# A change to a kernel

A Trainium2 kernel in raw Bass. Each change is traced through the code before it is run; then its result is given, and at the end why.

## The inputs

From the reference program:

~~~python
D_MODEL = 2048
BATCH = 1
SEQ = 256
DEPTH = 1
N_META = 16
CHUNK = 64
NORM_EPS = 1e-6
NEG_BIG = -1e30
F_FLOOR = 1e-12
BRANCH_WIDTH = 1024
N_BRANCH = 3
A_HEADS = 8
A_DK = 128
A_DV = BRANCH_WIDTH // A_HEADS
B_HEADS = 4
B_DQK = 128
B_DV = BRANCH_WIDTH // B_HEADS
B_CONV = 4
C_HEADS = 16
C_DH = BRANCH_WIDTH // C_HEADS
C_DECAY_RANK = 64
C_ICLR_RANK = 64
C_LN_EPS = 64e-5
SPLITS = (
    A_HEADS * A_DK, A_HEADS * A_DK, BRANCH_WIDTH, BRANCH_WIDTH,
    B_HEADS * B_DQK, B_HEADS * B_DQK, BRANCH_WIDTH, BRANCH_WIDTH,
    B_HEADS, B_HEADS, BRANCH_WIDTH,
    BRANCH_WIDTH, BRANCH_WIDTH, BRANCH_WIDTH, C_DECAY_RANK, C_ICLR_RANK,
    BRANCH_WIDTH,
    D_MODEL, D_MODEL, D_MODEL,
)
N_IN = sum(SPLITS)
C_SHIFT_WIDTH = 3 * BRANCH_WIDTH + C_DECAY_RANK + C_ICLR_RANK
_first_inputs = first_inputs
_narrow_inputs = first_inputs
DEPTH_2 = 2
D_MIX = 2 * D_MODEL
EPS = 1e-6
POOL_WIDTH = D_MIX // 4
POOL_WINDOWS = (2, 4, 8, 16)
POOL_GROUP = POOL_WIDTH // 4
def setup_inputs(seed=0):
    out = dict(first_inputs(seed))
    for name, value in second_inputs(seed + 1).items():
        if name != "x":
            out[name + "_2"] = value
    return out
def setup_inputs(seed=0):
    import zlib
    import numpy as np
    out = dict(_drawn_inputs(seed))
    spreads = {}
    factors = {'meta_tokens_2': 8.0,
     'pre_norm_w_2': 6.095,
     'post_norm_w_2': 8.0,
     'pool_scale_2': 8.0,
     'conv_b_2': 64.0,
     'dt_bias_2': 4.188,
     'a_log_2': 15.417,
     'd_skip_2': 64.0,
     'ssd_norm_w_2': 64.0}
    for name, (base, spread) in spreads.items():
        noise = np.random.default_rng([zlib.crc32(name.encode()), seed]).standard_normal(out[name].shape)
        drawn = base * np.exp(spread * noise) if base else spread * noise
        out[name] = jnp.asarray(drawn.astype(out[name].dtype))
    for name, factor in factors.items():
        out[name] = (out[name] * factor).astype(out[name].dtype)
    return out
~~~

## The kernel

This version passes the check below. Parts that the changes do not touch are left out, as marked.

~~~python
from contextlib import ExitStack
import numpy as np
import concourse.bass as bass
from concourse import mybir
ALU = mybir.AluOpType
ACT = mybir.ActivationFunctionType
F32 = mybir.dt.float32
U8 = mybir.dt.uint8
AX_X = mybir.AxisListType.X
P = 128
D = 2048
KT = D // P
SEQ, META = 256, 16
T = SEQ + META
# ... lines 15 to 18 left out
EPS = 1e-6
C_LN_EPS = 64e-5
B_HEADS = 4
# ... lines 22 to 35 left out
def shape_constants():
    eye = np.eye(P, dtype=np.float32)
    ones = np.ones((P, P), np.float32)
    blk = np.kron(np.eye(2, dtype=np.float32), np.ones((64, 64), np.float32))
# ... lines 40 to 52 left out
    floats = np.concatenate([eye, ones, blk, reset, small, causal, pick, inverse], axis=1)
# ... lines 54 to 56 left out
for _n, _w in (("eye", P), ("ones", P), ("blk", P), ("reset", T), ("small", N_SMALL * C), ("causal", P),
# ... lines 58 to 81 left out
lb_in lb_exp tok_ready hg_exp hg_in hg_m ml_act ml_in ml_pe rk_act rk_in rk_pe rk_tok rk_free ups_in exp_in exp_used conv_in sq_in sq_done sq_sum meta2_in p2_in pw_in rope_in ssd_done act_pe score_ready score_masked top_ready keep_ready relu_ready relu_used b2_act b2_in b2_pe out_ready out_done
""".split()
def rope_tables():
    out = []
    for d in (128, 64):
# ... lines 87 to 90 left out
        cos, sin = np.ones((d, T), np.float32), np.zeros((d, T), np.float32)
# ... lines 92 to 106 left out
    def go(self, k=1):
        self.n += k
        return self.n
# ... lines 110 to 115 left out
def build(nc, ins, out):
# ... lines 117 to 119 left out
    with ctx:
# ... lines 121 to 138 left out
        eye, ones, blk64, reset = const("eye"), const("ones"), const("blk"), const("reset")
# ... lines 140 to 151 left out
        def real(a):
            return a[:, :, META:T]
        S = {name: sem(name) for name in NAMES}
# ... lines 155 to 157 left out
        work_full, work_free = S["work_full"], S["work_free"]
# ... lines 159 to 174 left out
        def wbank(n):
            return bank[2 + (n - 1) % 4]
# ... lines 177 to 208 left out
        def section_pe(pe, n, rhs, first=0):
            at = [u.go(n) - n for u in uses["pe"]]
            t0 = tiles["pe"].go(8 * n) - 8 * n
            with pe.Fori(0, n) as i:
                for s in range(SLOTS):
                    pe.wait_ge(w_loaded[s], i * 16 + 16 * (at[s] + 1))
                    for j in range(2):
                        pe.wait_ge(proj_free, i * 8 + (t0 + 2 * s + j + 1))
                        for k in range(KT):
                            mm = pe.matmul(bank[j][:, first:T], ring[:, s, k, j * P:(j + 1) * P], rhs[:, k, first:T],
# ... lines 219 to 254 left out
        def section_act(act, n, dst, function=ACT.Copy, scale=1.0, first=0):
            t0 = tiles["act"].go(8 * n) - 8 * n
            with act.Fori(0, n) as i:
                for j in range(8):
                    act.wait_ge(proj_full, i * 8 + (t0 + j + 1))
                    act.activation(dst[:, bass.ds(i * 8 + j, 1), first:T], bank[j % 2][:, first:T].unsqueeze(1), function,
                                   scale=scale).then_inc(proj_free, 1)
# ... lines 262 to 264 left out
        def norm_bank(act):
            u = norm_uses[count["act"]["norms"].go() - 1]
            act.wait_ge(work_full, u)
            return wbank(u)
        def rms_root_act(act, first=0):
            row = sm[:, first:T]
            act.preload_act_table(ACT.Ln)
            act.activation(row, norm_bank(act)[:, first:T], ACT.Ln, bias=eps[:, 0:1]).then_inc(work_free, 1)
            act.drain()
            act.activation(row, row, ACT.Exp, scale=-0.5).then_inc(S["rms_rstd"], 1)
# ... lines 275 to 277 left out
        def gate_products(pe, n):
            for _ in range(n):
                at = gates["pe"].go() - 1
                t, k = at // KT % KT, at % KT
                s, j = t // 2 % (2 if at >= 2 * KT * KT else SLOTS), t % 2
                if k == 0:
                    if j == 0:
                        pe.wait_ge(w_loaded[s], 16 * uses["pe"][s].go())
                    pe.wait_ge(proj_free, tiles["pe"].go())
                mm = pe.matmul(bank[j][:, META:T], ring[:, s, k, j * P:(j + 1) * P], xnT[:, k, META:T],
                               start=(k == 0), stop=(k == KT - 1))
                if k == KT - 1:
                    mm.then_inc(proj_full, 1)
        def gates_pe(pe, n):
            gate_products(pe, n * KT)
        def gates_act(act, n):
            for _ in range(n):
# ... lines 295 to 298 left out
                act.activation(hT[:, t % KT, META:T], bank[t % 2][:, META:T], ACT.Exp, scale=-1.0).then_inc(proj_free, 1)
# ... lines 300 to 337 left out
        def sums_pe(pe, src, n, weights, per=1, first=0):
            for h in range(n):
                u = work["pe"].go()
                pe.wait_ge(work_free, u)
                for j in range(per):
                    mm = pe.matmul(wbank(u)[:, first:T], weights, src[:, per * h + j, first:T],
                                   start=(j == 0), stop=(j == per - 1))
                mm.then_inc(work_full, 1)
        def silu_times(v, y, tmp, z, exps, count):
            v.wait_ge(exps, count)
            y, tmp, z = real(y), real(tmp), real(z)
# ... lines 349 to 374 left out
        def hgrn_act(act):
# ... lines 376 to 382 left out
            act.activation(real(g[4]), real(q), ACT.Exp, scale=-1.0).then_inc(S["hg_exp"], 1)
            section_act(act, 1, f)
            act.drain()
            act.activation(flat(g[5]), flat(f), ACT.Exp, scale=-1.0).then_inc(S["hg_exp"], 1)
            section_act(act, 1, g[2])
            act.wait_ge(S["hg_in"], 1)
            act.activation(flat(g[4]), flat(f), ACT.Exp).then_inc(S["hg_exp"], 1)
            act.activation(flat(g[5]), flat(g[5]), ACT.Ln).then_inc(S["hg_exp"], 1)
            section_act(act, 1, g[3], first=META)
            act.drain()
            act.activation(real(g[6]), real(g[3]), ACT.Exp, scale=-1.0).then_inc(S["hg_exp"], 1)
# ... lines 394 to 404 left out
            for n, m in enumerate(ENDS + [None]):
# ... lines 406 to 412 left out
                act.activation(me, se, ACT.Exp)
                act.activation(mo, po, ACT.Exp).then_inc(S["hg_exp"], 1)
                gates_act(act, 1)
            work["act"].go(8)
            for h in range(8):
                u = work["act"].go()
                act.wait_ge(work_full, u)
                act.activation(g[4][:, h, META:T], wbank(u)[:, META:T], ACT.Copy).then_inc(work_free, 1)
            act.drain()
            act.activation(real(g[5]), real(g[4]), ACT.Square).then_inc(S["hg_exp"], 1)
            gates_act(act, KT - 5 - len(ENDS) - 2)
            work["act"].go(8)
            act.preload_act_table(ACT.Ln)
            act.wait_ge(S["hg_in"], len(ENDS) + 3)
            act.activation(real(g[2]), real(g[2]), ACT.Ln)
            act.drain()
            for part in (slice(0, 2), slice(2, W8)):
                act.activation(real(g[2])[:, part], real(g[2])[:, part], ACT.Exp, scale=-0.5).then_inc(S["hg_exp"], 1)
# ... lines 431 to 439 left out
        def hgrn_pe(pe):
# ... lines 441 to 452 left out
            for n, m in enumerate([0] + ENDS + [None]):
                pe.wait_ge(S["hg_m"], n + 1)
                kk, qq = (g[1], g[0]) if m == 0 else (g[2], g[2])
                for h in range(8):
                    u = work["pe"].go()
                    pe.wait_ge(work_free, u)
                    b = wbank(u)
# ... lines 460 to 478 left out
            for h in range(8):
                u = work["pe"].go()
                pe.wait_ge(work_free, u)
                b, c = wbank(u), slice(h * P, (h + 1) * P)
# ... lines 483 to 485 left out
            gate_products(pe, 12)
            pe.wait_ge(work_free, work["pe"].n + 4)
            pe.wait_ge(S["hg_exp"], 6 + len(ENDS) + 1)
            sums_pe(pe, g[5], 8, ones, first=META)
            gate_products(pe, (KT - 5 - len(ENDS) - 1) * KT - 12)
        def hgrn_dve(v):
# ... lines 492 to 506 left out
            plus_one_inverse(v, real(g[4]))
            v.scalar_tensor_tensor(real(q), real(q), P ** -0.5, real(g[4]), ALU.mult, ALU.mult)
# ... lines 509 to 532 left out
            plus_one_inverse(v, real(g[6]))
            v.tensor_tensor(real(g[6]), real(g[6]), real(g[3]), ALU.mult)
            def scores(n, m):
                for h in range(8):
                    u = work["dve"].go()
                    v.wait_ge(work_full, u)
                    b = wbank(u)
# ... lines 540 to 572 left out
            for h in range(8):
                u = work["dve"].go()
                v.wait_ge(work_full, u)
                v.tensor_scalar(g[2][:, h, META:T], wbank(u)[:, META:T], 1.0 / P, EPS, ALU.mult, ALU.add).then_inc(work_free, 1)
            v.drain()
            v.nop().then_inc(S["hg_in"], 1)
            y = real(g[4])
            v.tensor_tensor(y, y, across(vec("hgrn_norm_g"), width=SEQ), ALU.mult)
            v.drain()
            v.tensor_tensor(y, y, real(g[6]), ALU.mult)
            v.drain()
            for h in range(8):
                if h in (0, 2):
                    v.wait_ge(E, 6 + len(ENDS) + 2 + h // 2)
                v.tensor_tensor(y[:, h], y[:, h], real(g[2])[:, h], ALU.mult).then_inc(S["y_tile"], 1)
            v.drain()
            v.nop().then_inc(S["y_ready"], 1)
        def to_tokens_pe(pe, src):
            for i, (t0, n) in enumerate(TT):
                for half in range(2):
                    u = turns["pe"].go()
                    pe.wait_ge(turn_free, u)
                    for j in range(4):
                        mm = pe.transpose(tbank(u)[0:n, j * P:(j + 1) * P], src[:, 4 * half + j, t0:t0 + n], eye)
                    mm.then_inc(turn_full, 1)
        def to_tokens_act(act):
            for i, (t0, n) in enumerate(TT):
                for half in range(2):
                    u = turns["act"].go()
                    act.wait_ge(turn_full, u)
                    act.activation(tok3[0:n, i, 512 * half:512 * half + 512], tbank(u)[0:n, :], ACT.Copy)\
                       .then_inc(turn_free, 1)
            act.drain()
            act.nop().then_inc(S["tok_ready"], 1)
        ROWS = wk[0:4]
        IG, FG, LF, TMP, B_, GMAX, ONE = range(7)
        E_AT = [(0, 0), (272, 128), (416, 256)]
        E_END = 432
        gcol = sm[:, 308:320].rearrange("p (i h) -> p i h", i=3)
        mlsc = [flat(g[0])[:, E_END * i:E_END * (i + 1)] for i in range(2)]
        mlm = [flat(g[0])[:, 864 + T * i:864 + T * (i + 1)] for i in range(2)]
        mld = flat(g[0])[:, 1408:1408 + T]
        ml = {e: {s: Turn() for s in ("act", "in", "pe")} for e in ("act", "pe", "dve")}
        def one_hot(rows, c):
            return eye[0:rows, c:c + 1].to_broadcast([rows, P])
        def mlstm_gates_pe(pe):
            pe.wait_ge(w_loaded[1], 16 * uses["pe"][1].go(2))
            pe.wait_ge(proj_free, tiles["pe"].go(2) - 1)
            for k in range(KT):
                mm = pe.matmul(bank[0][0:36, 0:T], ring[:, 1, k, 0:36], xnT[:, k, :], start=(k == 0), stop=(k == KT - 1))
            mm.then_inc(proj_full, 2)
        def mlstm_pe(pe):
            c = ml["pe"]
            evicted = tiles["pe"].n + 2
            gates_pe(pe, 2)
            pe.wait_ge(proj_free, evicted)
            pe.wait_ge(br_free, 4 * NM + 2)
            to_tokens_pe(pe, g[1])
            gates_pe(pe, 1)
            pe.wait_ge(S["ml_pe"], c["pe"].go(2))
            u = work["pe"].go()
            pe.wait_ge(work_free, u)
            for i, (t0, n) in enumerate(TT):
                mm = pe.transpose(wbank(u)[0:n, 4 * i:4 * i + 4], ROWS[:, IG, t0:t0 + n], eye[0:4, 0:4])
            mm.then_inc(work_full, 1)
            gates_pe(pe, 3)
            pe.wait_ge(S["tok_ready"], 2)
            for h in range(B_HEADS):
                for row in (GMAX, B_):
                    u = work["pe"].go()
                    pe.wait_ge(work_free, u)
                    pe.matmul(wbank(u)[:, 0:T], one_hot(4, h), ROWS[:, row, :], start=True, stop=True)\
                      .then_inc(work_full, 1)
                u = work["pe"].go()
                pe.wait_ge(work_free, u)
                for (at, t0), (_, n) in zip(E_AT, TT):
                    mm = pe.matmul(wbank(u)[0:n, at:at + T - t0], g[5][:, 4 + h, t0:t0 + n], g[5][:, h, t0:T],
                                   start=True, stop=True)
                mm.then_inc(work_full, 1)
                gates_pe(pe, 1)
                pe.wait_ge(S["ml_pe"], c["pe"].go())
                sc = mlsc[h % 2]
                for out_tile in range(3):
                    u = work["pe"].go()
                    pe.wait_ge(work_free, u)
                    for i, (t0, n) in enumerate(TT):
                        v0, at = h * 256 + out_tile * P, E_AT[i][0]
                        lhsT = ones[0:n, :] if out_tile == 2 else tok3[0:n, i, v0:v0 + P]
                        mm = pe.matmul(wbank(u)[:, t0:T], lhsT, sc[0:n, at:at + T - t0], start=(i == 0), stop=(i == 2))
                    mm.then_inc(work_full, 1)
# ... lines 663 to 673 stand in the diff
            section_act(act, 1, g[2], ACT.Exp, -1.0, META)
            act.wait_ge(S["ml_in"], c["in"].go())
            act.activation(flat(g[4]), flat(g[5]), ACT.Exp, scale=-1.0).then_inc(S["ml_act"], 1)
            act.wait_ge(proj_full, tiles["act"].go(2))
            act.activation(ROWS[:, IG, :], bank[0][0:4, 0:T], ACT.Copy)
            act.activation(ROWS[:, FG, :], bank[0][32:36, 0:T], ACT.Copy).then_inc(proj_free, 2)
            section_act(act, 1, g[3], first=META)
            act.wait_ge(S["ml_in"], c["in"].go())
            act.activation(ROWS[:, TMP, :], ROWS[:, TMP, :], ACT.Exp, scale=-1.0)
            act.drain()
            act.activation(ROWS[:, TMP, :], ROWS[:, TMP, :], ACT.Ln, bias=1.0).then_inc(S["ml_act"], 1)
            act.activation(real(g[6]), real(g[3]), ACT.Exp, scale=-1.0).then_inc(S["ml_act"], 1)
            gates_act(act, 2)
            to_tokens_act(act)
            gates_act(act, 4)
            for h in range(B_HEADS):
                act.wait_ge(S["ml_in"], c["in"].go())
                sc = mlsc[h % 2]
                act.activation(sc[:, 0:416], sc[:, 0:416], ACT.Exp, scale=-1.0)
                act.activation(sc[0:16, 416:E_END], sc[0:16, 416:E_END], ACT.Exp, scale=-1.0)
                act.activation(mlm[h % 2], mlm[h % 2], ACT.Exp, scale=-1.0)
                act.drain()
                act.nop().then_inc(S["ml_act"], 1)
                gates_act(act, 2)
            act.wait_ge(S["ml_in"], c["in"].go())
            act.activation(flat(g[5]), flat(g[4]), ACT.Square).then_inc(S["ml_act"], 1)
            gates_act(act, 1)
            act.preload_act_table(ACT.Ln)
            act.wait_ge(S["ml_in"], c["in"].go())
            act.activation(g[0][:, 0:4], g[0][:, 0:4], ACT.Ln)
            act.drain()
            act.activation(g[0][:, 0:4], g[0][:, 0:4], ACT.Exp, scale=-0.5).then_inc(S["ml_act"], 1)
            gates_act(act, 1)
        def mlstm_dve(v):
            c = ml["dve"]
            t0 = tiles["dve"].go(34) - 34
            v.wait_ge(proj_free, t0 + 8 + 2)
            cw = PVC["mlstm_conv"]
            with v.Fori(0, W8) as j:
                src, dst = g[0][:, bass.ds(j, 1), :], g[5][:, bass.ds(j, 1), :]
                v.tensor_scalar(dst, src, pv[:, bass.ds(j + (cw + 24), 1)], None, ALU.mult)
                for d in range(1, 4):
                    v.drain()
                    v.scalar_tensor_tensor(dst[:, :, d:T], src[:, :, 0:T - d], pv[:, bass.ds(j + (cw + 8 * (3 - d)), 1)],
                                           dst[:, :, d:T], ALU.mult, ALU.add)
            v.drain()
            v.nop().then_inc(S["ml_in"], 1)
            v.wait_ge(S["ml_act"], 1)
            plus_one_inverse(v, flat(g[4]))
            v.scalar_tensor_tensor(g[5][:, 0:4], g[5][:, 0:4], P ** -0.5, g[4][:, 0:4], ALU.mult, ALU.mult)
            v.tensor_tensor(g[5][:, 4:8], g[5][:, 4:8], g[4][:, 4:8], ALU.mult)
            v.drain()
            v.nop().then_inc(S["ml_pe"], 1)
            plus_one_inverse(v, real(g[2]))
            v.wait_ge(proj_free, t0 + 26 + 2)
            v.wait_ge(S["bias_in"], 32)
            v.memset(ROWS[:, ONE, :], 1.0)
            v.tensor_scalar(ROWS[:, FG, :], ROWS[:, FG, :], sm[0:4, 305:306], None, ALU.add)
            v.tensor_scalar(ROWS[:, IG, :], ROWS[:, IG, :], sm[0:4, 304:305], None, ALU.add)
            v.drain()
            v.tensor_scalar(ROWS[:, LF, :], ROWS[:, FG, :], 0.0, None, ALU.min)
            v.scalar_tensor_tensor(ROWS[:, TMP, :], ROWS[:, FG, :], -1.0, ROWS[:, FG, :], ALU.mult, ALU.max)
            v.drain()
            v.nop().then_inc(S["ml_in"], 1)
            v.wait_ge(S["ml_act"], 2)
            v.tensor_tensor(ROWS[:, LF, :], ROWS[:, LF, :], ROWS[:, TMP, :], ALU.subtract)
            v.drain()
            v.tensor_tensor_scan(ROWS[:, B_, :], ROWS[:, ONE, :], ROWS[:, LF, :], 0.0, ALU.mult, ALU.add)
            v.drain()
            v.tensor_tensor(ROWS[:, IG, :], ROWS[:, IG, :], ROWS[:, B_, :], ALU.subtract)
            v.drain()
            v.tensor_tensor_scan(ROWS[:, GMAX, :], ROWS[:, IG, :], ROWS[:, IG, :], 0.0, ALU.max, ALU.max)
            v.drain()
            v.tensor_tensor(ROWS[:, B_, :], ROWS[:, B_, :], ROWS[:, GMAX, :], ALU.add)
            v.drain()
            v.nop().then_inc(S["ml_pe"], 1)
            v.wait_ge(S["ml_act"], 3)
            plus_one_inverse(v, real(g[6]))
            v.tensor_tensor(real(g[6]), real(g[6]), real(g[3]), ALU.mult)
            u = work["dve"].go()
            v.wait_ge(work_full, u)
            v.tensor_copy(gcol[0:16, 2, :], wbank(u)[0:16, 8:12])
            v.tensor_copy(gcol[:, 0:2, :], wbank(u)[:, 0:8].rearrange("p (i h) -> p i h", i=2)).then_inc(work_free, 1)
            v.drain()
            for h in range(B_HEADS):
                sc, mt = mlsc[h % 2], mlm[h % 2]
                u = work["dve"].go()
                v.wait_ge(work_full, u)
                for i, (t0_, n) in enumerate(TT):
                    at = E_AT[i][0]
                    ins_ = v.tensor_scalar(sc[0:n, at:at + T - t0_], wbank(u)[0:n, t0_:T], gcol[0:n, i, h:h + 1], 0.0,
                                           ALU.subtract, ALU.max)
                ins_.then_inc(work_free, 1)
                u = work["dve"].go()
                v.wait_ge(work_full, u)
                v.tensor_copy(mt, wbank(u)[:, 0:T]).then_inc(work_free, 1)
                v.drain()
                v.nop().then_inc(S["ml_in"], 1)
                u = work["dve"].go()
                v.wait_ge(work_full, u)
                v.wait_ge(S["ml_act"], 4 + h)
                v.tensor_tensor(sc[0:16, 416:E_END], wbank(u)[0:16, 416:E_END], sc[0:16, 416:E_END], ALU.mult)
                v.tensor_tensor(sc[:, 0:416], wbank(u)[:, 0:416], sc[:, 0:416], ALU.mult).then_inc(work_free, 1)
                v.drain()
                for (at, _), (_, n) in zip(E_AT, TT):
                    v.tensor_tensor(sc[0:n, at:at + n], sc[0:n, at:at + n], causal[0:n, 0:n], ALU.mult)
                v.drain()
                v.nop().then_inc(S["ml_pe"], 1)
                un = work["dve"].go(3) - 2
                v.wait_ge(work_full, un + 2)
                v.scalar_tensor_tensor(mld, wbank(un + 2)[:, 0:T], -1.0, mt, ALU.mult, ALU.max)
                v.drain()
                v.tensor_tensor(mld, wbank(un + 2)[:, 0:T], mld, ALU.max)
                v.drain()
                v.reciprocal(mld, mld)
                v.drain()
                for j in range(2):
# ... lines 791 to 796 stand in the diff
                v.wait_ge(work_full, u)
                v.scalar_tensor_tensor(g[4][:, 2 * h:2 * h + 2, :], wbank(u)[:, 0:T].unsqueeze(1).to_broadcast([P, 2, T]),
# ... lines 799 to 804 stand in the diff
            v.tensor_tensor(gate, gate, across(vec("mlstm_norm_g"), width=SEQ), ALU.mult)
            v.drain()
# ... lines 807 to 813 stand in the diff
            y = real(g[4])
            v.tensor_tensor(y, y, gate, ALU.mult)
            v.drain()
            v.wait_ge(S["ml_act"], n + 1)
            for h in range(B_HEADS):
                y2 = y[:, 2 * h:2 * h + 2]
                v.tensor_tensor(y2, y2, g[0][:, h:h + 1, META:T].to_broadcast([P, 2, SEQ]), ALU.mult).then_inc(S["y_tile"], 2)
            v.drain()
            v.nop().then_inc(S["y_ready"], 1)
        wa = tok[:, 1536:1536 + T]
        ups = tok[:, 2048:3072]
        tmp8 = tok[:, 0:W8 * T].rearrange("p (a t) -> p a t", t=T)
        dots = sm[0:16, 0:T]
        chunk_decay = sm[:, 320:352].rearrange("p (a c) -> p a c", c=NC)
        rk = {e: {s: Turn() for s in ("act", "in", "pe", "tok")} for e in ("act", "pe", "dve")}
        def blocks(a):
            return a.rearrange("p (n t) -> p n t", t=C)
        by_b, by_k = (ring[:, s].rearrange("p k c -> p (k c)").rearrange("p (j c w t) -> p j c w t", j=W8, c=NC, w=2)
                      for s in (2, 3))
        inv = flat(g[4])[:, 0:2048].rearrange("p (j c t) -> p j c t", j=W8, c=NC)
        invT = tok[:, 0:2048].rearrange("p (j c t) -> p j c t", j=W8, c=NC)
        turned_y = [blocks(tok[:, 2048 + 512 * i:2560 + 512 * i]) for i in range(2)]
        rhs_sb, u_sb = turned_y
        v_tok = flat(wk)[:, 0:2048].rearrange("p (j c t) -> p j c t", j=W8, c=NC)
        k_tok, b_tok = (a[:, :, 0:256].rearrange("p j (c t) -> p j c t", c=NC) for a in (g[1], g[5]))
        first = flat(hT[:, 4:KT])
        wide_x = first[:, 0:1024].rearrange("p (x j n) -> p x j n", x=4, j=W8)
        ltM, lakM, invM, invTM, vM, rhsM, uM = (blocks(first[:, 1024 + 2 * C * i:1024 + 2 * C * (i + 1)]) for i in range(7))
        wideT = first[:, 2048:2560].rearrange("p (x g n) -> p x g n", x=2, g=2)
        stateM = blocks(first[:, 2720:2720 + 512])
        def state(c):
            return stateM if c == 0 else by_b[:, :, c, 1, :]
        def span(c):
            return slice(META + C * c, META + C * (c + 1))
        def rmask(i, n):
            return small[:, i, :].unsqueeze(1).to_broadcast([P, n, C])
        STEPS = [(m, q) for m in RLEV[1:] for q in range(5 if m < META else 4)]
        def step_blocks(q):
            if q == 4:
                return [(i, ltM[:, i, :], invM[:, i, :], invTM[:, i, :]) for i in range(2)]
            return [(NC * i + c, by_b[:, 2 * q + i, c, 1, :], inv[:, 2 * q + i, c, :], invT[:, 2 * q + i, c, :])
                    for i in range(2) for c in range(NC)]
        def step_invs(q):
            if q == 4:
                return 2, invM, invTM
            return 8, blocks(flat(g[4])[:, 512 * q:512 * q + 512]), blocks(tok[:, 512 * q:512 * q + 512])
        def rwkv_low_rank_pe(pe):
            pe.wait_ge(w_loaded[1], 16 * uses["pe"][1].go())
            t = tiles["pe"].go(2) - 1
            pe.wait_ge(proj_free, t)
            for k in range(KT):
                mm = pe.matmul(bank[0][:, 0:T], ring[:, 1, k, 0:P], xnT[:, k, :], start=(k == 0), stop=(k == KT - 1))
            mm.then_inc(proj_full, 2)
        def rwkv_up_pe(pe):
            pe.wait_ge(S["ups_in"], 32)
            pe.wait_ge(S["rk_act"], rk["pe"]["act"].go())
            for j in range(W8):
                for part in (0, 64):
                    u = work["pe"].go()
                    pe.wait_ge(work_free, u)
                    pe.matmul(wbank(u)[:, 0:T], ups[part:part + 64, j * P:(j + 1) * P], wa[part:part + 64, :],
                              start=True, stop=True).then_inc(work_full, 1)
        def rwkv_norms_pe(pe):
            pe.wait_ge(S["rk_act"], rk["pe"]["act"].go(3))
            sums_pe(pe, g[3], W8, blk64)
        def rwkv_dots_pe(pe):
            pe.wait_ge(S["rk_pe"], rk["pe"]["pe"].go())
            u = work["pe"].go()
            pe.wait_ge(work_free, u)
            for j in range(W8):
                mm = pe.matmul(wbank(u)[0:16, 0:T], pick[:, 14 - 2 * j:30 - 2 * j], wk[:, j, :],
                               start=(j == 0), stop=(j == W8 - 1))
            mm.then_inc(work_full, 1)
        FILL = [64, 8, 16, 16, 64]
        def rwkv_pe(pe):
            def use():
                u = work["pe"].go()
                pe.wait_ge(work_free, u)
                return wbank(u)
            def turn():
# ... lines 894 to 919 left out
            gate_products(pe, FILL[0])
# ... lines 921 to 1001 left out
            for c in range(NC):
                b = use()
                pairs(b, by_k[:, :, c, 1, :], v_tok[:, :, c, :], True, False)
                gate_products(pe, FILL[1])
# ... lines 1006 to 1010 left out
                gate_products(pe, FILL[1])
# ... lines 1012 to 1016 left out
                gate_products(pe, FILL[1])
# ... lines 1018 to 1025 left out
            gate_products(pe, FILL[2])
            rk["pe"]["act"].n = 8
            head_sums(g[4])
            gate_products(pe, FILL[3])
            head_sums(g[5])
            gate_products(pe, FILL[4])
        def rwkv_act(act):
            def wait():
                act.wait_ge(S["rk_in"], rk["act"]["in"].go())
            def fn(dst, src, f, scale=1.0):
                act.activation(dst, src, f, scale=scale).then_inc(S["rk_act"], 1)
# ... lines 1037 to 1042 left out
            fn(flat(g[4]), flat(g[4]), ACT.Exp, -1.0)
            fn(flat(g[5]), flat(g[5]), ACT.Exp, -1.0)
# ... lines 1045 to 1048 left out
            fn(flat(g[4]), flat(g[4]), ACT.Exp)
# ... lines 1050 to 1053 left out
            fn(flat(g[4]), flat(tmp8), ACT.Exp)
            wait()
            fn(flat(g[4]), flat(tmp8), ACT.Exp, -1.0)
            wait()
            for j in range(W8):
                act.wait_ge(proj_full, tiles["act"].go())
                act.activation(g[3][:, j, META:T], bank[j % 2][:, META:T], ACT.Copy)
                act.activation(wk[:, j, META:T], bank[j % 2][:, META:T], ACT.Exp, scale=-1.0).then_inc(proj_free, 1)
# ... lines 1062 to 1090 left out
            fn(real(g[5]), real(g[4]), ACT.Square)
            gates(FILL[3])
            wait()
            act.activation(real(g[6]), real(g[6]), ACT.Ln)
            act.drain()
            fn(real(g[6]), real(g[6]), ACT.Exp, -0.5)
            gates(FILL[4])
        def rwkv_dve(v):
            def full():
                u = work["dve"].go()
                v.wait_ge(work_full, u)
                return wbank(u)
# ... lines 1103 to 1173 left out
            v.memset(first[:, 0:1024], 0.0)
# ... lines 1175 to 1276 left out
            v.tensor_tensor(real(g[4]), real(g[4]), real(g[3]), ALU.mult)
# ... lines 1278 to 1281 left out
        def block_end_pe(pe):
# ... lines 1283 to 1287 left out
            for name in ("meta", "own", "both"):
                pe.wait_ge(work_free, work["pe"].go())
                banks[name] = wbank(work["pe"].n)
                if name == "meta":
                    norm_uses.append(work["pe"].n)
            for t in range(KT):
# ... lines 1294 to 1317 left out
                if t == 8:
                    pe.wait_ge(S["meta_sq"], 1)
                    for k in range(KT):
                        mm = pe.matmul(banks["meta"][:, 0:META], ones, squares1[:, k, 0:META], start=(k == 0), stop=(k == KT - 1))
                    mm.then_inc(work_full, 1)
            def step(k):
# ... lines 1324 to 1328 left out
                for name, acc in (("own", acc_own), ("both", acc_both)):
                    pe.matmul(banks[name][:, META:T], ones, acc[:, META:T], start=True, stop=False)
                pe.wait_ge(S["rms_sq"], count["pe"]["rms_sq"].go(KT))
                for name, weights in (("own", ones), ("both", gf2[:, KT - 1:KT].to_broadcast([P, P]))):
# ... lines 1333 to 1336 left out
        def block_end_act(act):
# ... lines 1338 to 1341 left out
            for t in range(KT):
                act.wait_ge(proj_full, tiles["act"].go())
                act.activation(squares1[:, t, META:T], bank[t % 2][:, META:T], ACT.Square, scale=SQ).then_inc(S["rms_sq"], 1)
                act.activation(hT[:, t, META:T], bank[t % 2][:, META:T], ACT.Copy).then_inc(proj_free, 1)
                if t == 4:
                    b = turned()[:, 0:KT * META].rearrange("p (k t) -> p k t", t=META)
                    act.activation(squares1[:, :, 0:META], b, ACT.Square, scale=SQ).then_inc(S["meta_sq"], 1)
# ... lines 1349 to 1352 left out
                if t == 8:
                    row = sm[:, 0:META]
                    act.activation(row, norm_bank(act)[:, 0:META], ACT.Ln, bias=eps[:, 0:1]).then_inc(work_free, 1)
                    act.drain()
                    act.activation(row, row, ACT.Exp, scale=-0.5).then_inc(S["rms_rstd"], 1)
                if t == 5:
                    act.wait_ge(S["rows_in"], 1)
                if t >= 5:
                    act.drain()
                    for k in range(raw.n, min(raw.n + 2, t + 1)):
                        raw.go()
                        act.activation(xnT[:, k, META:T], hT[:, k, META:T], ACT.Copy, scale=gpre[:, k:k + 1])\
                           .then_inc(S["raw_in"], 1)
            act.preload_act_table(ACT.Ln)
            act.wait_ge(S["rows_in"], 2)
            act.activation(l_row[:, META:T], c_row[:, META:T], ACT.Ln)
            act.wait_ge(S["rows_in"], 3)
            act.activation(n_row[:, META:T], n_row[:, META:T], ACT.Ln, bias=eps[:, 0:1]).then_inc(S["rms_rstd"], 1)
            act.drain()
            act.activation(sm[:, META:T], l_row[:, META:T], ACT.Exp, scale=-0.5)
            act.wait_ge(S["rows_in"], 4)
            act.activation(c_row[:, META:T], c_row[:, META:T], ACT.Exp, scale=-0.5).then_inc(S["rms_rstd"], 1)
        def block_end_dve(v):
# ... lines 1376 to 1409 left out
            v.tensor_scalar(c, wbank(work["dve"].n)[:, META:T], EPS, None, ALU.add).then_inc(work_free, 1)
# ... lines 1411 to 1415 left out
            v.tensor_tensor(n, wbank(work["dve"].n)[:, META:T], n, ALU.mult).then_inc(work_free, 1)
# ... lines 1417 to 1582 left out
        def layers_pe(pe):
            def use():
                pe.wait_ge(work_free, work["pe"].go())
                return wbank(work["pe"].n)
# ... lines 1587 to 1591 left out
            def section(n, first=0):
                at = [u.go(n) - n for u in uses["pe"]]
                t0 = tiles["pe"].go(8 * n) - 8 * n
                with pe.Fori(0, n) as i:
                    for s in range(SLOTS):
                        pe.wait_ge(w_loaded[s], i * 16 + (at[s] * 16 + 16))
                        for j in range(2):
                            pe.wait_ge(proj_free, i * 8 + (t0 + (2 * s + j + 1)))
                            project(bank[j][:, first:T], s, j * P, P, first).then_inc(proj_full, 1)
            def project(out_, s, c, m, first=0):
                for k in range(KT):
                    mm = pe.matmul(out_, ring[:, s, k, c:c + m], xnT[:, k, first:T], start=(k == 0), stop=(k == KT - 1))
                return mm
            def tile(s, c, m, first=0):
                pe.wait_ge(proj_free, tiles["pe"].go())
                b = bank[(tiles["pe"].n - 1) % 2]
                project(b[0:m, first:T], s, c, m, first).then_inc(proj_full, 1)
            def loaded(s, parts=1):
                pe.wait_ge(w_loaded[s], 16 * uses["pe"][s].go(parts))
            for layer in range(LAYERS):
                m0 = begin(layer)
                if layer:
                    b = use()
                    norm_uses.append(work["pe"].n)
                    def step(k):
                        wait("rms_sq")
                        mm = pe.matmul(b[:, 0:T], ones, squares[:, k, :], start=(k == 0), stop=(k == KT - 1))
# ... lines 1619 to 1646 left out
                def group_sums(gr):
                    b = use()
                    wait("sq_sum")
                    pe.matmul(b[:, m0:T], ones, G[:, 2 + gr // 2, 4 * (gr % 2), m0:T], start=True, stop=True).then_inc(work_full, 1)
# ... lines 1651 to 1718 left out
                for t0, n in TQ[1:]:
                    for pair in range(8):
                        first, second = turn(), turn()
                        for po, b in ((0, first), (64, second)):
# ... lines 1723 to 1774 left out
                pe.matmul(b[:, m0:T], ones, acc_own[:, m0:T], start=True, stop=False)
                wait("rms_sq", KT)
                pe.matmul(b[:, m0:T], ones, squares[:, KT - 1, m0:T], start=False, stop=True).then_inc(work_full, 1)
# ... lines 1778 to 1802 left out
        def layers_act(act):
# ... lines 1804 to 1808 left out
            def section(n, dst, first=0):
                t0 = tiles["act"].go(8 * n) - 8 * n
                with act.Fori(0, n) as i:
                    for j in range(8):
                        act.wait_ge(proj_full, i * 8 + (t0 + (j + 1)))
                        act.activation(dst[:, bass.ds(i * 8 + j, 1), first:T], bank[j % 2][:, first:T].unsqueeze(1), ACT.Copy)\
                           .then_inc(proj_free, 1)
            def tile(dst, m, first=0):
                act.wait_ge(proj_full, tiles["act"].go())
                act.activation(dst[:, first:T], bank[(tiles["act"].n - 1) % 2][0:m, first:T], ACT.Copy)\
# ... lines 1819 to 1822 left out
            for layer in range(LAYERS):
                m0 = begin(layer)
                if layer:
                    pre = vec2("pre_norm_w_2", 16)
                    for k in range(KT):
                        wait("h_tile")
                        act.activation(squares[:, k, :], hT[:, k, :], ACT.Square, scale=SQ).then_inc(S["rms_sq"], 1)
                        act.activation(xnT[:, k, :], hT[:, k, :], ACT.Copy, scale=pre[:, k:k + 1]).then_inc(S["raw_in"], 1)
# ... lines 1831 to 1840 left out
                def gate_tile(dst):
# ... lines 1842 to 1844 left out
                    act.activation(exp_slot()[:, m0:T], b, ACT.Exp, scale=-1.0).then_inc(proj_free, 1)
                def conv_exp(t):
                    wait("conv_in")
                    act.activation(exp_slot(), wk[:, t % W8, :], ACT.Exp, scale=-1.0).then_inc(S["exp_in"], 1)
# ... lines 1849 to 1854 left out
                for t in range(3 * W8):
# ... lines 1856 to 1858 left out
                    if t == 2:
                        wait("b2_in")
                        act.activation(rows[:, ZZ, :], rows[:, ZZ, :], ACT.Exp)
                        act.activation(alog2, alog2, ACT.Exp)
# ... lines 1863 to 1867 left out
                for half in range(2):
# ... lines 1869 to 1873 left out
                    for pair in range(8):
                        wait("b2_in")
                        for hh, d in enumerate(decay):
                            h = 16 * half + 2 * pair + hh
                            for a, n, at, p0, p1 in decay_pieces(m0):
                                act.activation(d[0:n, at:at + p1 - p0], steps_at[hh][0:n, p0:p1], ACT.Relu,
                                               bias=cols2[0:n, 3 + a, h:h + 1], scale=-1.0)
                            act.drain()
                            act.activation(d[:, m0:416], d[:, m0:416], ACT.Exp, scale=-1.0)
                            act.activation(d[0:16, 416:L_END], d[0:16, 416:L_END], ACT.Exp, scale=-1.0)
# ... lines 1884 to 1890 left out
                act.activation(r4, r4, ACT.Ln)
                act.drain()
                act.activation(r4, r4, ACT.Exp, scale=-0.5)
# ... lines 1894 to 1915 left out
                act.activation(g[3][:, :, m0:T], a_gate[:, :, m0:T], ACT.Exp, scale=-1.0).then_inc(S["b2_act"], 1)
# ... lines 1917 to 1919 left out
                for h in range(8):
                    for i in queries:
# ... lines 1922 to 1924 left out
                        act.activation(p, p, ACT.Exp, bias=nmax[0:n, i:i + 1], scale=P ** -0.5,
# ... lines 1926 to 1937 left out
                for k in range(KT):
                    wait("b2_in")
                    act.activation(squares[:, k, m0:T], xnT[:, k, m0:T], ACT.Square, scale=SQ).then_inc(S["rms_sq"], 1)
# ... lines 1941 to 1949 left out
        def layers_dve(v):
            def wait(name, k=1):
                v.wait_ge(S[name], count["dve"][name].go(k))
            def full():
                v.wait_ge(work_full, work["dve"].go())
                return wbank(work["dve"].n)
# ... lines 1956 to 1966 left out
            ones_row = ones[:, 0:1]
            for layer in range(LAYERS):
# ... lines 1969 to 2012 left out
                for j in range(0, W8, 2):
                    v.wait_ge(work_full, work["dve"].go(2))
                    for jj in (j, j + 1):
                        v.scalar_tensor_tensor(y_pool[:, jj, m0:T], wbank(work["dve"].n - 1 + jj - j)[:, m0:T],
# ... lines 2017 to 2097 left out
                def group_mean(gr):
                    v.tensor_scalar(means[:, gr, m0:T], full()[:, m0:T], 1.0 / 512, EPS, ALU.mult, ALU.add).then_inc(work_free, 1)
# ... lines 2100 to 2288 left out
        def _(pool):
            pool.dma_start(gain_rows, ins["norm_g"].flatten().rearrange("(a b) -> a b", b=P)).then_inc(S["gain_in"], 16)
            pool.memset(hT[:, 0:1, :], 1.0).then_inc(S["warm_in"], 1)
            pool.memset(eps[:], EPS).then_inc(S["stack_zero"], 1)
# ... lines 2293 to 2378 left out
        def _(act):
# ... lines 2380 to 2384 left out
            act.preload_act_table(ACT.Ln)
# ... lines 2386 to 2388 left out
            act.activation(junk[0:META, 0:D], m_tok, ACT.Square, scale=SQ, accum_out=ssq[0:META, 3:4]).then_inc(S["x_sq"], 1)
# ... lines 2390 to 2392 left out
            act.activation(junk[:, 0:D], x_tok[0], ACT.Square, scale=SQ, accum_out=ssq[:, 0:1]).then_inc(S["x_sq"], 1)
# ... lines 2394 to 2396 left out
            act.activation(junk[:, 0:D], x_tok[1], ACT.Square, scale=SQ, accum_out=ssq[:, 1:2]).then_inc(S["x_sq"], 1)
            act.drain()
            act.activation(ssq[:, 0:2], ssq[:, 0:2], ACT.Ln, bias=eps[:, 0:1])
            act.activation(ssq[0:META, 3:4], ssq[0:META, 3:4], ACT.Ln, bias=eps[0:META, 0:1])
            act.drain()
            act.activation(rstd3[:, 0:2], ssq[:, 0:2], ACT.Exp, scale=-0.5)
            act.activation(rstd3[0:META, 2:3], ssq[0:META, 3:4], ACT.Exp, scale=-0.5).then_inc(S["x_rstd"], 1)
# ... lines 2404 to 2409 left out
            act.activation(sm[:, 296:304], sm[:, 296:304], ACT.Exp).then_inc(S["lb_exp"], 1)
# ... lines 2411 to 2476 left out
~~~

## The check

Each version is built for the chip and then run in the instruction-level simulator with its race detector on. The run must end, and the outputs must be finite and agree with the reference within bounds. A version can fail by a data race, a semaphore race, a deadlock, NaN or inf, wrong values, a read of memory that it has not written, or a refusal by the build. The simulator fills memory that was never written with NaN and refuses most reads of bytes that still belong to an earlier tile. The race detector takes semaphore waits and drains, with what follows from them, as order. Queue order serves between TensorE's matmuls and transposes, except in the row-tile case below; on another engine it does not order a compute instruction's write after an earlier compute instruction's read, whatever the distance. It also counts as data races, when nothing orders them, two engines on one PSUM bank and 32-partition quadrant, reads included; two matmuls from different row tiles of one tiling mode into one bank and quadrant; and two Pool instructions in which different Q7 cores both read or both write the same 16 partitions, the cores being counted from each operand's start partition. A wait on an engine's compute instruction covers its earlier compute instructions. Most reads of SBUF or PSUM bytes last written under another tensor's name are refused, padding included.

## Change 1, to the kernel above

~~~diff
--- before.py
+++ after.py
@@ -663,11 +663,11 @@
                 gates_pe(pe, 1)
             gate_products(pe, 8)
             pe.wait_ge(S["ml_pe"], c["pe"].go())
-            sums_pe(pe, g[4], B_HEADS, ones, per=2)
-            gate_products(pe, 9)
-            pe.wait_ge(S["ml_act"], 3 + B_HEADS + 1)
-            sums_pe(pe, g[5], B_HEADS, ones, per=2)
-            gate_products(pe, 15)
+            sums_pe(pe, g[1], B_HEADS, ones)
+            gate_products(pe, 12)
+            pe.wait_ge(S["ml_pe"], c["pe"].go())
+            sums_pe(pe, g[1][:, B_HEADS:], B_HEADS, ones, first=META)
+            gate_products(pe, 12)
         def mlstm_act(act):
             c = ml["act"]
             section_act(act, 2, G[:, 0:2].rearrange("p a b t -> p (a b) t"))
@@ -791,6 +791,8 @@
                     v.tensor_tensor(g[4][:, 2 * h + j, :], wbank(un + j)[:, 0:T], mld, ALU.mult).then_inc(work_free, 1)
                 v.drain()
                 v.nop().then_inc(work_free, 1)
+                v.tensor_tensor(g[1][:, h, :], g[4][:, 2 * h, :], g[4][:, 2 * h + 1, :], ALU.add)
+            v.drain()
             v.nop().then_inc(S["ml_pe"], 1)
             for h in range(B_HEADS):
                 u = work["dve"].go()
@@ -799,6 +801,11 @@
                                        -1.0 / 256, g[4][:, 2 * h:2 * h + 2, :], ALU.mult, ALU.add).then_inc(work_free, 1)
             v.drain()
             v.nop().then_inc(S["ml_in"], 1)
+            v.wait_ge(S["ml_act"], 3 + B_HEADS + 1)
+            halves_sq = real(g[5]).rearrange("p (h j) t -> p h j t", j=2)
+            v.tensor_tensor(real(g[1])[:, B_HEADS:], halves_sq[:, :, 0], halves_sq[:, :, 1], ALU.add)
+            v.drain()
+            v.nop().then_inc(S["ml_pe"], 1)
             gate = real(g[6])
             v.tensor_tensor(gate, gate, real(g[2]), ALU.mult)
             v.drain()
@@ -807,7 +814,7 @@
             for h in range(B_HEADS):
                 u = work["dve"].go()
                 v.wait_ge(work_full, u)
-                v.tensor_scalar(g[0][:, h, :], wbank(u)[:, 0:T], 1.0 / 256, EPS, ALU.mult, ALU.add).then_inc(work_free, 1)
+                v.tensor_scalar(g[0][:, h, META:T], wbank(u)[:, META:T], 1.0 / 256, EPS, ALU.mult, ALU.add).then_inc(work_free, 1)
             v.drain()
             v.nop().then_inc(S["ml_in"], 1)
             n = 3 + B_HEADS + 1
~~~

### Trace

1. The diff, hunk by hunk.
   - `mlstm_pe`: the mean sums read `g[1]` tiles 0..3 with `per=1`, where they read `g[4]` pairs. The variance sums read `g[1]` tiles 4..7 with `first=META`. The `ml_act` wait becomes a second `ml_pe` wait. Filler counts go from 8, 9, 15 to 8, 12, 12.
   - `mlstm_dve`, head loop: a new add writes `g[1][:, h, :]` from the two halves in `g[4]`; a drain follows the loop.
   - `mlstm_dve`, after centring: a new wait on `ml_act`, an add of `g[5]` halves into `g[1]` tiles 4..7, a drain, and an `ml_pe` increment.
   - `mlstm_dve`, variance eviction: `g[0][:, h, META:T]` is written instead of `g[0][:, h, :]`.

2. Do the `ml_pe` counts agree? DVE increments after the q/k gates (1), after the row scans (2), once per head (3..6), after the head loop (7), and at the new nop (8). PE takes `go(2)` = 2, then 3..6 in the head loop, then 7 and 8. Each wait has its own DVE increment, so the counts agree.

3. Does the new `ml_act` wait point at the Square? `mlstm_act` increments 1, 2, 3 before the heads and 4..7 in them; the Square gives 8. `3 + B_HEADS + 1` is 8, and the later `n + 1` is 9, from the final Exp. The counts match.

4. Can the moved wait close a cycle? DVE waits for the Square. The Square waits for `ml_in`, which DVE increments just before its wait, after evicting the four mean sums. Those sums need `ml_pe` 7, already given. PE runs 8 products, the mean sums, 12 products, then waits for 8. The filler totals 32 = 2·KT, the same as 8 + 9 + 15. The 12 products finish tile one (8) and begin tile two (4); the old split also began tile two, with one product. ScalarE's two evictions match two tiles: `gates_act(act, 1)` after the Square and another after the Exp. No printed wait closes a cycle.

5. Is `g[1]` free when head 0's sum is written? It held the values that `to_tokens_pe(pe, g[1])` transposes. PE then waits for `tok_ready` and issues the head's matmuls, and DVE writes `g[1]` only after `v.wait_ge(work_full, un + 2)`. Matmuls complete in program order by the Trainium skill's TensorE page, and a wait on one covers earlier PE work. ScalarE's filling of `g[1]` precedes the transposes through `proj_free`. The old reads and the write are therefore ordered.

6. Is the new add ordered against its neighbours? Each head writes `g[4][:, 2h]` and `g[4][:, 2h+1]`, then has `v.drain()`, then the add. The loop's closing drain covers the `g[1]` writes before `ml_pe` becomes 7. The later in-place update of `g[4]` also comes after that drain. The second add reads `g[5]` after the Square is complete and writes tiles 4..7, which the mean sums do not read. Its own drain precedes the increment to 8.

7. Are shapes and arithmetic right? `real(g[5])` is 8 tiles by 256 columns; regrouping gives 4 heads by 2 halves, and the second add takes 4 tiles by 256 into `real(g[1])[:, 4:]`. All operands lie in SBUF from partition 0. Ones weights on the sum of two halves give the same total as `per=2`. The variance matmul writes bank columns 16..271, and DVE reads exactly those. No unwritten PSUM column is read.

8. What still reads `g[0]` over its old range? Before the change, DVE wrote columns 0..271 of `g[0]` tiles 0..3. Now columns 0..15 of each are left alone. ScalarE is unchanged: `act.activation(g[0][:, 0:4], g[0][:, 0:4], ACT.Ln)`, with no `real()` and no `META:T`, then Exp at scale -0.5 over the same range. By contrast, the HGRN counterpart uses `real(g[2])` for both.

9. What lies in those 16 columns? The flat positions are 0..15, 272..287, 544..559 and 816..831. `mlsc[0]` is flat 0..431 and `mlsc[1]` is 432..863, so all four runs fall in the score buffers.
   - Positions 0..15: head 2's scores for queries 0..15, in the block multiplied by `causal`. On partitions 16..127 the key lies after every such query, so the value is 0.
   - Positions 272..287: the diagonal block of the second token tile, likewise 0 on partitions above 15.
   - Positions 544..559: `mlsc[1]` offset 112, head 3, queries 112..127; the masked entries are 0 and the unmasked products can have either sign.
   - Positions 816..831: offset 384, that is 272 + 112, with the same structure.

   These bytes were written on all 128 partitions under the same tensor, so this is neither an unwritten read nor a stale-name read. PE's score reads precede the `work_full` that DVE waited on before `ml_in`, so it is not a race either.

10. What does Ln make of them? Ln(0) is -inf, and Ln of a negative score is NaN. The following Exp with scale -0.5 turns -inf into +inf. The zeros come from the mask, not from the data, so this happens on every schedule.

11. Does the rubbish reach an output? The final multiply reads only `g[0][:, h:h + 1, META:T]`, so y is clean in its 256 columns. Later uses of `g[0]` are in lines left out. The failure therefore rests on non-finite values on the way, which the check counts as a fault if it inspects intermediate results.

12. Weighing. Semaphore counts, ordering of `g[1]`, filler totals and shapes all close. The narrowed eviction without a narrowed Ln feeds masked zeros and signed scores to a logarithm, with certain -inf and very likely NaN on ScalarE. The forecast is NaN or inf on the way. The remaining chance of a pass is that only outputs are inspected, since the affected columns are not used by the branch's own result.

Verdict before the run: it produces NaN or inf (chance of passing: 22 in 100).

### Result

The version produced NaN or inf.

~~~text
NonfiniteError: dt.float32@G_set:[[15232, 128], [1, 1088]]_acted has 4064 nonfinite elements, 2.918198529411765%
~~~

## Trying a fix

Steps 8 to 10 found it: 1088 columns are the four 272-column tiles of `ACT.Ln`, and the masked zeros in the four 16-column runs number 1912 + 1912 + 120 + 120 = 4064. Step 10's NaN from signed scores adds nothing to that count.

~~~diff
--- before.py
+++ after.py
@@ -701,7 +701,7 @@
             act.preload_act_table(ACT.Ln)
             act.wait_ge(S["ml_in"], c["in"].go())
-            act.activation(g[0][:, 0:4], g[0][:, 0:4], ACT.Ln)
+            act.activation(g[0][:, 0:4, META:T], g[0][:, 0:4, META:T], ACT.Ln)
             act.drain()
-            act.activation(g[0][:, 0:4], g[0][:, 0:4], ACT.Exp, scale=-0.5).then_inc(S["ml_act"], 1)
+            act.activation(g[0][:, 0:4, META:T], g[0][:, 0:4, META:T], ACT.Exp, scale=-0.5).then_inc(S["ml_act"], 1)
             gates_act(act, 1)
         def mlstm_dve(v):
~~~

Ln and Exp now cover exactly the columns that the variance eviction writes and the final multiply reads, so no masked zero reaches the logarithm. Semaphore counts and the drain between the two stay as they were. The remaining risk is a left-out reader of `g[0]` columns 0..15, which now keep finite scores, or an ordering fault on `g[1]` that the first message hid. Both look unlikely. Chance of passing: 90 in 100.

The patched version passed the check.

The run confirms that narrowing both activations ends the non-finite values; the patched version was not run on a chip. It cures the fault and gives up no part of the change and no overlap: no wait, drain or count is altered. The meta columns of `g[0]` keep finite scores, and the pass shows no left-out reader that the check refuses. The two edits were run only together.

## Why change 1 failed

The rule, from the check's own message, is that an activation's results must be finite, here even in columns that the final multiply does not read. Before the change the eviction covered `0:T` with a scaled sum of squares plus `EPS`, so every column that reached the logarithm was positive.

On a chip (not run) y reads only `META:T`, and the patched version leaves the raw scores in the other columns, so only the checker objects as far as the printed lines show.

The trace in hindsight. Steps 8 to 10 decided it, and they hold in their account of the full-width Ln over stale masked scores.

Step 12 is wrong in "very likely NaN": the masked zeros account for every counted element, so the unmasked scores gave no non-finite element in this run. Step 10's "Ln of a negative score is NaN" is therefore not borne out either. Why is not shown. The definitions of `TT` and the contents of `causal` stand in left-out lines; the exact match with 4064 bears out the reading of them.

Steps 2 to 4 hold on recounting: `ml_pe` 7 and 8, `ml_act` 8 and 9, fillers 8 + 12 + 12 = 32.

The doubt in steps 11 and 12, whether intermediate results are inspected, is settled: they are. Later uses of `g[0]` in left-out lines stay unseen; the patched version passed with them.

To carry over. When a change narrows the columns that one engine writes into a reused buffer, find every later activation that still covers the dropped columns and work out what they hold; where its results there are not finite, narrow it too or keep those columns written, as they were before the change.
